# Cleanup of module-level helpers and of the semaphore allocation lines in `program`

A Trainium2 kernel in raw Bass, reviewed for correctness before it was run.

## The reference

~~~python
import jax, jax.numpy as jnp
from jax import lax
import numpy as np
D_MODEL = 1024
BATCH = 1
SEQ = 2048
DEPTH = 1
DEC_BATCH = 8
DEC_SEQ = 1
PAST_LEN = 4096
PAGE_SIZE = 128
HEAD_DIM = 64
N_MEM_HEADS = 4
D_MEM = N_MEM_HEADS * HEAD_DIM
D_ATT = D_MODEL // 2
N_ATT_HEADS = D_ATT // HEAD_DIM
N_KV_HEADS = 2
D_KV = N_KV_HEADS * HEAD_DIM
D_CONV = D_MODEL - D_ATT - D_MEM
N_CONV_GROUPS = D_CONV // HEAD_DIM
D_MIX = D_ATT + D_CONV + D_MEM
N_IDX_HEADS = 8
IDX_DIM = 64
TOPK_MAX = 256
CONV_WIDTH = 3
N_MEM = 256
ROPE_THETA = 10000.0
RMS_EPS = 1e-6
Q_BLOCK = 128
PROJ_SPLITS = (
    ("q", D_ATT), ("k", D_KV), ("v", D_KV), ("g_att", D_ATT),
    ("q_idx", N_IDX_HEADS * IDX_DIM), ("k_idx", IDX_DIM), ("w_idx", N_IDX_HEADS),
    ("u", D_CONV), ("b_conv", D_CONV), ("c_conv", D_CONV), ("g_conv", D_CONV),
    ("q_mem", D_MEM), ("g_mem", D_MEM),
)
D_IN_PROJ = sum(w for _, w in PROJ_SPLITS)
kernel_name = "hybrid_dsa_shortconv_memory_step"
def rms_norm(x, g):
    xf = x.astype(jnp.float32)
    y = xf * lax.rsqrt(jnp.mean(xf * xf, axis=-1, keepdims=True) + RMS_EPS)
    return (y * g.astype(jnp.float32)).astype(x.dtype)
def rope(x, pos):
    half = x.shape[-1] // 2
    inv = ROPE_THETA ** (-jnp.arange(half, dtype=jnp.float32) / half)
    ang = pos.astype(jnp.float32)[:, None] * inv[None, :]
    cos = jnp.cos(ang)[:, None, :]
    sin = jnp.sin(ang)[:, None, :]
    xf = x.astype(jnp.float32)
    x1, x2 = xf[..., :half], xf[..., half:]
    return jnp.concatenate([x1 * cos - x2 * sin, x2 * cos + x1 * sin], axis=-1).astype(x.dtype)
def split_proj(zz):
    out = {}
    off = 0
    for name, w in PROJ_SPLITS:
        out[name] = zz[..., off:off + w]
        off += w
    return out
def front(x, pos, g_pre, w_in):
    B, S, _ = x.shape
    z = split_proj(rms_norm(x, g_pre) @ w_in)
    q = rope(z["q"].reshape(B, S, N_ATT_HEADS, HEAD_DIM), pos)
    k = rope(z["k"].reshape(B, S, N_KV_HEADS, HEAD_DIM), pos)
    v = z["v"].reshape(B, S, N_KV_HEADS, HEAD_DIM)
    q_idx = rope(z["q_idx"].reshape(B, S, N_IDX_HEADS, IDX_DIM), pos)
    k_idx = rope(z["k_idx"].reshape(B, S, 1, IDX_DIM), pos)[:, :, 0]
    return z, q, k, v, q_idx, k_idx, z["w_idx"]
def indexer_scores(q_idx, w_idx, k_idx, valid):
    dots = jnp.einsum("bqhd,bld->bqhl", q_idx, k_idx, preferred_element_type=jnp.float32) * (IDX_DIM ** -0.5)
    s = jnp.einsum("bqh,bqhl->bql", w_idx.astype(jnp.float32) * (N_IDX_HEADS ** -0.5), jax.nn.relu(dots))
    return jnp.where(valid, s, -jnp.inf)
def attend_selected(q, k_sel, v_sel, valid):
    B, Q, H, D = q.shape
    qg = q.reshape(B, Q, N_KV_HEADS, H // N_KV_HEADS, D)
    s = jnp.einsum("bqhgd,bqnhd->bqhgn", qg, k_sel, preferred_element_type=jnp.float32) * (D ** -0.5)
    s = jnp.where(valid[:, :, None, None, :], s, -jnp.inf)
    p = jax.nn.softmax(s, axis=-1)
    o = jnp.einsum("bqhgn,bqnhd->bqhgd", p.astype(v_sel.dtype), v_sel)
    return o.reshape(B, Q, H * D)
def mem_kv(mem, g_memnorm, w_mem_kv):
    B, M, _ = mem.shape
    kv = rms_norm(mem, g_memnorm) @ w_mem_kv
    mk = kv[..., :D_MEM].reshape(B, M, N_MEM_HEADS, HEAD_DIM)
    mv = kv[..., D_MEM:].reshape(B, M, N_MEM_HEADS, HEAD_DIM)
    return mk, mv
def mem_attend(q_mem, mk, mv):
    B, S, _ = q_mem.shape
    q = q_mem.reshape(B, S, N_MEM_HEADS, HEAD_DIM)
    s = jnp.einsum("bqhd,bmhd->bhqm", q, mk, preferred_element_type=jnp.float32) * (HEAD_DIM ** -0.5)
    p = jax.nn.softmax(s, axis=-1)
    return jnp.einsum("bhqm,bmhd->bqhd", p.astype(mv.dtype), mv).reshape(B, S, D_MEM)
def short_conv(u_ext, conv_w):
    T = u_ext.shape[1] - (CONV_WIDTH - 1)
    out = conv_w[0] * u_ext[:, 0:T]
    for j in range(1, CONV_WIDTH):
        out = out + conv_w[j] * u_ext[:, j:j + T]
    return out
def merge(x, z, att, conv, mo, w_out, g_post):
    o = jnp.concatenate([att * jax.nn.silu(z["g_att"]),
                         conv * jax.nn.silu(z["g_conv"]),
                         mo * jax.nn.silu(z["g_mem"])], axis=-1) @ w_out
    return x + rms_norm(o, g_post)
def layer_prompt(x, mem, g_pre, w_in, conv_w, g_memnorm, w_mem_kv, w_out, g_post):
    B, S, _ = x.shape
    pos = jnp.arange(S, dtype=jnp.int32)
    z, q, k, v, q_idx, k_idx, w_idx = front(x, pos, g_pre, w_in)
    n_sel = min(TOPK_MAX, S // 4)
    nblk = S // Q_BLOCK
    def blocks(a):
        return a.reshape((B, nblk, Q_BLOCK) + a.shape[2:]).swapaxes(0, 1)
    def one_block(args):
        qb, qib, wb, tb = args
        valid = (pos[None, :] <= tb[:, None])[None]
        scores = indexer_scores(qib, wb, k_idx, valid)
        _, sel = lax.top_k(scores, n_sel)
        k_sel = jax.vmap(lambda kk, ii: kk[ii])(k, sel)
        v_sel = jax.vmap(lambda vv, ii: vv[ii])(v, sel)
        return attend_selected(qb, k_sel, v_sel, sel <= tb[None, :, None])
    att = lax.map(one_block, (blocks(q), blocks(q_idx), blocks(w_idx), pos.reshape(nblk, Q_BLOCK)))
    att = att.swapaxes(0, 1).reshape(B, S, D_ATT)
    u = z["c_conv"] * z["u"]
    u_ext = jnp.concatenate([jnp.zeros((B, CONV_WIDTH - 1, D_CONV), u.dtype), u], axis=1)
    conv = z["b_conv"] * short_conv(u_ext, conv_w)
    conv_state = u_ext[:, -(CONV_WIDTH - 1):]
    mk, mv = mem_kv(mem, g_memnorm, w_mem_kv)
    mo = mem_attend(z["q_mem"], mk, mv)
    y = merge(x, z, att, conv, mo, w_out, g_post)
    return y, k, v, k_idx, conv_state, mk, mv
def layer_sample(x, cache_k, cache_v, cache_kidx, mem_k, mem_v, conv_state, page_table,
                 g_pre, w_in, conv_w, w_out, g_post):
    B, T, _ = x.shape
    n_pages = page_table.shape[1]
    page = cache_k.shape[1]
    past = n_pages * page
    L = past + T
    pos = past + jnp.arange(T, dtype=jnp.int32)
    z, q, k, v, q_idx, k_idx, w_idx = front(x, pos, g_pre, w_in)
    kidx_past = cache_kidx[page_table].reshape(B, past, IDX_DIM)
    kidx_all = jnp.concatenate([kidx_past, k_idx], axis=1)
    key_pos = jnp.arange(L, dtype=jnp.int32)
    valid = (key_pos[None, :] <= pos[:, None])[None]
    scores = indexer_scores(q_idx, w_idx, kidx_all, valid)
    n_sel = min(TOPK_MAX, L // 4)
    _, sel = lax.top_k(scores, n_sel)
    in_past = (sel < past)[..., None, None]
    pg = jnp.clip(sel // page, 0, n_pages - 1)
    phys_page = jax.vmap(lambda pt, g: pt[g])(page_table, pg)
    row = phys_page * page + sel % page
    k_flat = cache_k.reshape(-1, N_KV_HEADS, HEAD_DIM)
    v_flat = cache_v.reshape(-1, N_KV_HEADS, HEAD_DIM)
    j_new = jnp.clip(sel - past, 0, T - 1)
    k_sel = jnp.where(in_past, k_flat[row], jax.vmap(lambda kk, jj: kk[jj])(k, j_new))
    v_sel = jnp.where(in_past, v_flat[row], jax.vmap(lambda vv, jj: vv[jj])(v, j_new))
    att = attend_selected(q, k_sel, v_sel, sel <= pos[None, :, None])
    u = z["c_conv"] * z["u"]
    u_ext = jnp.concatenate([conv_state.astype(u.dtype), u], axis=1)
    conv = z["b_conv"] * short_conv(u_ext, conv_w)
    new_conv_state = u_ext[:, -(CONV_WIDTH - 1):]
    mo = mem_attend(z["q_mem"], mem_k, mem_v)
    y = merge(x, z, att, conv, mo, w_out, g_post)
    return y, k, v, k_idx, new_conv_state
def setup_inputs(seed: int = 0) -> dict:
    key = jax.random.key(seed)
    ks = jax.random.split(key, 20)
    n_pages = PAST_LEN // PAGE_SIZE
    n_used = DEC_BATCH * n_pages
    n_pool = n_used + max(1, n_used // 4)
    f32 = jnp.float32
    nrm = lambda k, shape, s=1.0: (jax.random.normal(k, shape, f32) * s)
    page_table = jax.random.permutation(ks[10], n_pool)[:n_used].reshape(DEC_BATCH, n_pages).astype(jnp.int32)
    return {
        "x_prompt": nrm(ks[0], (BATCH, SEQ, D_MODEL)),
        "x_sample": nrm(ks[1], (DEC_BATCH, DEC_SEQ, D_MODEL)),
        "mem_prompt": nrm(ks[2], (BATCH, N_MEM, D_MODEL)),
        "cache_k": nrm(ks[3], (DEPTH, n_pool, PAGE_SIZE, N_KV_HEADS, HEAD_DIM)),
        "cache_v": nrm(ks[4], (DEPTH, n_pool, PAGE_SIZE, N_KV_HEADS, HEAD_DIM)),
        "cache_kidx": nrm(ks[5], (DEPTH, n_pool, PAGE_SIZE, IDX_DIM)),
        "cache_mem_k": nrm(ks[6], (DEPTH, DEC_BATCH, N_MEM, N_MEM_HEADS, HEAD_DIM)),
        "cache_mem_v": nrm(ks[7], (DEPTH, DEC_BATCH, N_MEM, N_MEM_HEADS, HEAD_DIM)),
        "state_conv": nrm(ks[8], (DEPTH, DEC_BATCH, CONV_WIDTH - 1, D_CONV)),
        "page_table": page_table,
        "g_pre": 1.0 + nrm(ks[11], (DEPTH, D_MODEL), 0.1),
        "w_in": nrm(ks[12], (DEPTH, D_MODEL, D_IN_PROJ), D_MODEL ** -0.5),
        "conv_w": nrm(ks[13], (DEPTH, CONV_WIDTH, D_CONV), CONV_WIDTH ** -0.5),
        "g_memnorm": 1.0 + nrm(ks[14], (DEPTH, D_MODEL), 0.1),
        "w_mem_kv": nrm(ks[15], (DEPTH, D_MODEL, 2 * D_MEM), D_MODEL ** -0.5),
        "w_out": nrm(ks[16], (DEPTH, D_MIX, D_MODEL), D_MIX ** -0.5),
        "g_post": 1.0 + nrm(ks[17], (DEPTH, D_MODEL), 0.1),
    }
def reference(x_prompt, x_sample, mem_prompt, cache_k, cache_v, cache_kidx, cache_mem_k, cache_mem_v,
              state_conv, page_table, g_pre, w_in, conv_w, g_memnorm, w_mem_kv, w_out, g_post):
    xp, xs = x_prompt, x_sample
    kp, vp, ip, cp, mkp, mvp = [], [], [], [], [], []
    ksm, vsm, ism, csm = [], [], [], []
    for l in range(DEPTH):
        xp, k_l, v_l, i_l, c_l, mk_l, mv_l = layer_prompt(
            xp, mem_prompt, g_pre[l], w_in[l], conv_w[l], g_memnorm[l], w_mem_kv[l], w_out[l], g_post[l])
        kp.append(k_l); vp.append(v_l); ip.append(i_l); cp.append(c_l); mkp.append(mk_l); mvp.append(mv_l)
        xs, k_s, v_s, i_s, c_s = layer_sample(
            xs, cache_k[l], cache_v[l], cache_kidx[l], cache_mem_k[l], cache_mem_v[l], state_conv[l],
            page_table, g_pre[l], w_in[l], conv_w[l], w_out[l], g_post[l])
        ksm.append(k_s); vsm.append(v_s); ism.append(i_s); csm.append(c_s)
    return (xp, xs,
            jnp.stack(kp), jnp.stack(vp), jnp.stack(ip), jnp.stack(cp), jnp.stack(mkp), jnp.stack(mvp),
            jnp.stack(ksm), jnp.stack(vsm), jnp.stack(ism), jnp.stack(csm))
_drawn_inputs = setup_inputs
def setup_inputs(seed=0):
    import zlib
    import numpy as np
    out = dict(_drawn_inputs(seed))
    spreads = {}
    factors = {}
    for name, (base, spread) in spreads.items():
        noise = np.random.default_rng([zlib.crc32(name.encode()), seed]).standard_normal(out[name].shape)
        drawn = base * np.exp(spread * noise) if base else spread * noise
        out[name] = __import__('jax').numpy.asarray(drawn.astype(out[name].dtype))
    for name, factor in factors.items():
        out[name] = (out[name] * factor).astype(out[name].dtype)
    return out
~~~

## The kernel before

This version passed the check below.

Parts that the change does not touch are left out, as marked.

~~~python
from contextlib import ExitStack
import concourse.bass as bass
from concourse import mybir
F32 = mybir.dt.float32
F32R = mybir.dt.float32r
BF16 = mybir.dt.bfloat16
I32 = mybir.dt.int32
U32 = mybir.dt.uint32
ALU = mybir.AluOpType
ACT = mybir.ActivationFunctionType
AX = mybir.AxisListType.X
P = 128
SEQ, D, HD = 2048, 1024, 64
NT = SEQ // P
KD = D // P
NH, NKV, NIH = 8, 2, 8
DB, PAGE, NPG, NPOOL = 8, 128, 32, 320
NMEM, NMH = 256, 4
TOPK = 256
EPS = 1e-6
NEG = -3.0e38
MASK = 1.0e30
PAST = NPG * PAGE
W_IN = 3400
W1_PARTS = ((0, 0, 768), (768, 1280, 1864), (1352, 1864, 2888))
W1 = 768 + 1608
Q0, K0, V0, QI0, KI0, WI0, U0, B0, C0, G0 = 0, 512, 640, 768, 1280, 1344, 1352, 1608, 1864, 2120
W2A = (768, 1280)
W2B = (2888, 3400)
IDX_SCALE_A = float(NIH) ** -0.5
IDX_SCALE_B = float(HD) ** -0.5
SCALE = float(HD) ** -0.5
class Chain:
    def __init__(self, eng, sem):
        self.eng, self.sem, self.base, self.n = eng, sem, 0, 0
    def at(self, base):
        self.base, self.n = base, 0
    def inc(self, ins):
        ins.then_inc(self.sem, 1)
        self.n += 1
    def wait(self):
        self.eng.wait_ge(self.sem, self.base + self.n)
    def link(self, ins):
        self.inc(ins)
        self.wait()
class Mem:
    pass
class Sems:
    pass
class Dram:
    pass
def ds(i, n=1):
    return bass.ds(i, n)
def pair16(q, p):
    return 8 * q + (16 - 8 * p)
def heads_of(ap, n):
    return ap.rearrange("p (h x d) -> p h x d", h=n, x=2)
def bcast(ap, n):
    return ap.unsqueeze(1).to_broadcast([ap.shape[0], n, ap.shape[1]])
CONST_PARTS = [
    [
    ("ident", 128),
    ("causal", 128),
    ("pow", 32),
    ("bit", 32),
    ], [
    ("cos", NT * 32),
    ("sin", NT * 64),
    ("cos_s", 32),
    ("sin_s", 64),
    ], [
    ("blk", 128),
    ("low", 128),
    ("sel", 2 * 128),
    ("seln", 2 * 64),
    ("diag8", 64),
    ("iota", 128),
    ("slot", 128),
    ("blk4", 4),
    ("newbias", 8),
    ("last", 1),
]]
CONST_AT = {name: (j, sum(n for _, n in part[:at]), n)
            for j, part in enumerate(CONST_PARTS) for at, (name, n) in enumerate(part)}
CONST_N = [sum(n for _, n in part) for part in CONST_PARTS]
def constants():
    import numpy as np
    c = [np.zeros((P, n), np.float32) for n in CONST_N]
    def put(name, a):
        j, at, n = CONST_AT[name]
        c[j][:a.shape[0], at:at + n] = a.reshape(a.shape[0], n)
    half = HD // 2
    inv = (10000.0 ** (-np.arange(half) / half)).astype(np.float32)
    def rope(pos):
        ang = pos.astype(np.float32)[:, None] * inv[None, :]
        cos, sin = np.cos(ang).astype(np.float32), np.sin(ang).astype(np.float32)
        return cos, np.concatenate([-sin, sin], 1)
    put("ident", np.eye(P, dtype=np.float32))
    cos, sin = rope(np.arange(SEQ))
    put("cos", cos.reshape(NT, P, half).transpose(1, 0, 2))
    put("sin", sin.reshape(NT, P, HD).transpose(1, 0, 2))
    put("causal", np.where(np.arange(P)[None, :] <= np.arange(P)[:, None], 0.0, NEG).astype(np.float32))
    put("pow", np.tile(2.0 ** (30 - np.arange(32, dtype=np.float32)), (P, 1)).astype(np.float32))
    bit = np.array([1 << (29 - n) if n < 30 else 0 for n in range(32)], np.int32)
    put("bit", np.tile(bit.view(np.float32), (P, 1)))
# ... lines 106 to 116 left out
    put("iota", np.tile(np.arange(1, 129, dtype=np.float32), (P, 1)))
    put("slot", np.tile(np.arange(PAGE, dtype=np.float32), (P, 1)))
# ... lines 119 to 122 left out
SEQ_S = NT + 2
LOOP = 6
def rows_of(s):
    return DB if isinstance(s, int) and s == SEQ_S else P
def a_sync(sp, m, s, io):
# ... lines 128 to 158 left out
    def tile(i, p):
# ... lines 160 to 174 left out
        for half in range(2):
# ... lines 176 to 178 left out
            if half == 0:
                sp.wait_ge(s.cm, i + 1)
                sp.dma_start(io.cm_s[ds(i)].rearrange("a p n -> (a p) n"),
                             m.mc[:].rearrange("p b n -> p (b n)")).then_inc(s.st_cm, 16)
# ... lines 183 to 230 left out
def a_act(act, m, s):
# ... lines 232 to 243 left out
    def tile(i, p):
        if not isinstance(i, int) or i + 2 <= NT:
            square(i + 4, p, rows_of(i + 4))
        act.wait_ge(s.zc_done, 2 * i + 1)
        if not isinstance(i, int) or i >= 1:
            act.wait_ge(s.zc_read, 2 * i - 1)
        act.activation(m.csb[:], m.pc[0][:, 256:512], ACT.Copy).then_inc(s.cact, 1)
        act.wait_ge(s.zc_done, 2 * i + 2)
        if not isinstance(i, int) or i >= 1:
            act.wait_ge(s.cm, i)
        act.activation(m.eg[:], m.pc[1][:, 256:512], ACT.Exp, scale=-1.0).then_inc(s.cact, 1)
        for g in range(6):
            act.wait_ge(s.qk_tr, 6 * i + g + 1)
# ... lines 257 to 272 left out
    for i in range(1 + 2 * LOOP, NT):
        tile(i, i % 2)
    act.wait_ge(s.zc_done, 2 * NT + 1)
    act.wait_ge(s.zc_read, 2 * NT)
    act.activation(m.csb[:, 0:16], m.pc[0][:, 16:32], ACT.Copy).then_inc(s.cact, 1)
    act.wait_ge(s.zc_done, 2 * NT + 2)
    act.wait_ge(s.cm, NT)
    act.activation(m.eg[:, 0:16], m.pc[1][:, 16:32], ACT.Exp, scale=-1.0).then_inc(s.cact, 1)
def a_vector(dve, m, s):
    ch = Chain(dve, s.dv)
# ... lines 283 to 289 left out
    def take_xt(q, p, n=P):
        gain = m.gm if isinstance(q, int) and q < 2 else m.gp
        if not isinstance(q, int) or q >= 4:
            dve.wait_ge(s.zc_done, 2 * q - 6)
            dve.wait_ge(s.st_xt[p], pair16(q - 4, p))
        elif q >= 2:
# ... lines 296 to 301 left out
    def rope(src, dst, tmp, h, cos, sin, free):
# ... lines 303 to 310 left out
        dve.tensor_tensor(t4[:, :, 1, :], s4[:, :, 0, :], s1, ALU.mult).then_inc(free, 1)
        dve.wait_ge(s.z_read, ch.z)
        ch.wait()
        ch.link(dve.tensor_tensor(dst, dst, tmp, ALU.add))
    def split(dst, src, done):
        ch.link(dve.tensor_copy(dst[0].bitcast(F32R), src))
        dve.tensor_tensor(dst[1], src, dst[0], ALU.subtract).then_inc(done, 1)
    PER = 28
    def conv(i, p):
        ue = m.ue
        dve.wait_ge(s.cact, 2 * i + 1)
        u = m.pc[0][:, 0:256].rearrange("p (b n) -> p b n", b=2)
        dve.tensor_tensor(ue[:, p, :, 2:P + 2], u, m.csb[:].rearrange("p (b n) -> p b n", b=2),
                          ALU.mult).then_inc(s.zc_read, 1)
        dve.wait_ge(s.zc_read, 2 * i + 1)
        ch.inc(dve.tensor_copy(ue[:, 1 - p, :, 0:2], ue[:, p, :, P:P + 2]))
        for j in range(3):
# ... lines 328 to 335 left out
            ch.wait()
        dve.wait_ge(s.cact, 2 * i + 2)
        cv = m.cv[:].rearrange("p b n -> p (b n)")
        ch.inc(dve.tensor_tensor(cv, m.pc[1][:, 0:256], cv, ALU.mult))
        ch.link(dve.tensor_scalar(m.eg[:], m.eg[:], 1.0, None, ALU.add))
        ch.link(dve.reciprocal(m.eg[:], m.eg[:]))
        dve.tensor_tensor(m.eg[:], m.pc[1][:, 256:512], m.eg[:], ALU.mult).then_inc(s.zc_read, 1)
        dve.wait_ge(s.zc_read, 2 * i + 2)
        if not isinstance(i, int) or i >= 1:
            dve.wait_ge(s.st_cm, 16 * i)
        dve.tensor_tensor(m.mc[:].rearrange("p b n -> p (b n)"), cv, m.eg[:], ALU.mult).then_inc(s.cm, 1)
    def tile(i, p):
        first = isinstance(i, int) and i == 0
# ... lines 349 to 352 left out
        sin = con("sin").rearrange("p (t d) -> p t d", t=NT)[:, ds(i), :].rearrange("p a d -> p (a d)")
        dve.wait_ge(s.z_done, 3 * i + 1)
        if not first:
            dve.wait_ge(s.qk_tr, 6 * i - 4)
        ch.z = 3 * i + 1
        rope(m.pz[0][:], m.ra[:], m.rb[:], NH, cos, sin, s.z_read)
        split([m.qhl[:, :, x, :] for x in range(2)], m.ra[:].rearrange("p (h d) -> p h d", h=NH), s.split)
        dve.wait_ge(s.z_done, 3 * i + 2)
        if not first:
            dve.wait_ge(s.qk_tr, 6 * i - 2)
# ... lines 363 to 383 left out
        ch.link(dve.tensor_copy(m.khl[:, :, 0, :, :].bitcast(F32R), k4))
        dve.tensor_tensor(m.khl[:, :, 1, :, :], k4, m.khl[:, :, 0, :, :], ALU.subtract).then_inc(s.split, 1)
        dve.wait_ge(s.z_done, 3 * i + 3)
        if not first:
            dve.wait_ge(s.qk_tr, 6 * i)
# ... lines 389 to 412 left out
    rb = m.rb[0:DB, :]
    dve.wait_ge(s.z_done, 3 * NT + 1)
    ch.z = 3 * NT + 1
    rope(z0, m.ds[:, 0:512], rb, NH, cos, sin, s.z_read)
    dve.wait_ge(s.z_done, 3 * NT + 2)
    ch.inc(dve.tensor_copy(m.ds[:, 1152:1280], z1[:, 128:256]))
    ch.inc(dve.tensor_scalar(m.ds[:, 1344:1352], z1[:, 320:328], IDX_SCALE_A, IDX_SCALE_B, ALU.mult, ALU.mult))
# ... lines 420 to 422 left out
    rope(z1[:, 256:320], m.ds[:, 1280:1344], rb[:, 128:192], 1, cos, sin, s.z_read)
    dve.wait_ge(s.z_done, 3 * NT + 3)
    ch.z = 3 * NT + 4
    rope(z2, m.ds[:, 512:1024], rb, NH, cos, sin, s.z_read)
    dve.sem_inc(s.ds_q, 3)
    dve.tensor_copy(m.xts[:], m.xt[:, SEQ_S % 2, :, 0:DB]).then_inc(s.xts, 1)
    dve.wait_ge(s.cact, 2 * NT + 1)
    c2 = m.csb[:, 0:16].rearrange("p (b n) -> p b n", b=2)
    dve.tensor_tensor(m.uds[:], m.pc[0][:, 0:16].rearrange("p (b n) -> p b n", b=2), c2,
# ... lines 432 to 445 left out
    ch.wait()
    dve.wait_ge(s.cact, 2 * NT + 2)
    cvs, e16 = m.cvs[:].rearrange("p b n -> p (b n)"), m.eg[:, 0:16]
    ch.link(dve.tensor_tensor(cvs, m.pc[1][:, 0:16], cvs, ALU.mult))
# ... lines 450 to 453 left out
def a_tensor(pe, m, s):
# ... lines 455 to 471 left out
    def tile(i, p):
# ... lines 473 to 476 left out
        else:
            pe.wait_ge(s.z_read, 3 * i - 2)
        if first:
            pe.wait_ge(s.w1_ld[0], 16)
        project(m.pz[0][:], p, Q0, K0).then_inc(s.z_done, 1)
        if first:
            pe.wait_ge(s.mem_ev, 4)
        else:
            pe.wait_ge(s.z_read, 3 * i - 1)
        project(m.pz[1][:, 0:256], p, K0, QI0)
        if first:
            pe.wait_ge(s.w1_ld[1], 16)
        project(m.pz[1][:, 256:328], p, KI0, U0).then_inc(s.z_done, 1)
        if not first:
            pe.wait_ge(s.z_read, 3 * i)
        project(m.pz[2][:], p, QI0, KI0).then_inc(s.z_done, 1)
        turn_x(i + 3, 1 - p, rows_of(i + 3))
        if first:
            pe.wait_ge(s.w1_ld[2], 16)
        for bank, cols in ((0, (U0, C0)), (1, (B0, G0))):
            if not first:
                pe.wait_ge(s.zc_read, 2 * i - 1 + bank)
            for j in range(4):
                lo = cols[j // 2] + (j % 2) * P
                for k in range(KD):
                    mm = pe.matmul(m.pc[bank][:, j * P:(j + 1) * P], m.w1[:, k, lo:lo + P],
                                   m.xt[:, p, k, :], start=(k == 0), stop=(k == KD - 1))
            mm.then_inc(s.zc_done, 1)
        for g in range(6):
            bank = g % 2
# ... lines 507 to 510 left out
            if g in (0, 2, 4):
                pe.wait_ge(s.split, 3 * i + g // 2 + 1)
            src = (m.qhl, m.khl, m.ihl)[g // 2]
            for j in range(4 if g != 3 else 2):
# ... lines 515 to 541 left out
    pe.wait_ge(s.xt_ev, 2 * SEQ_S + 2)
    pe.wait_ge(s.z_read, 3 * NT)
    project(m.pz[0][0:DB, :], p, Q0, K0, DB).then_inc(s.z_done, 1)
    project(m.pz[1][0:DB, 0:256], p, K0, QI0, DB)
    project(m.pz[1][0:DB, 256:328], p, KI0, U0, DB).then_inc(s.z_done, 1)
    project(m.pz[2][0:DB, :], p, QI0, KI0, DB).then_inc(s.z_done, 1)
    pe.wait_ge(s.zc_read, 2 * NT)
    for bank, cols in ((0, (U0, C0)), (1, (B0, G0))):
        for j in range(4):
            lo = cols[j // 2] + (j % 2) * P
            for k in range(KD):
                mm = pe.matmul(m.pc[bank][:, j * DB:(j + 1) * DB], m.w1[:, k, lo:lo + P],
                               m.xt[:, p, k, 0:DB], start=(k == 0), stop=(k == KD - 1))
        mm.then_inc(s.zc_done, 1)
    pe.wait_ge(s.sc_ld, 16)
    pe.wait_ge(s.mkt, 1)
# ... lines 558 to 560 left out
STEPS = range(1, NT + 1)
BITS = 31
MORE_ITS = 2
HEAD_ITS = (3, 1, 1, 0, 1, 0, 1, 0)
# ... lines 565 to 601 left out
def b_sync(sp, m, s, io):
# ... lines 603 to 612 left out
    def load_idx(i):
        if i > TOPK // P:
            sp.wait_ge(s.d_last, i - TOPK // P)
        sp.dma_start(m.qi[:].rearrange("p h n -> p (h n)").bitcast(F32), io.qt_s[1, i]).then_inc(s.qi_ld, 16)
    sp.dma_start(m.xt2.rearrange("p k n -> p (k n)"), io.xt_s[0]).then_inc(s.xt2_ld, 16)
    load_idx(TOPK // P)
    for k in range(KD):
# ... lines 620 to 623 left out
    for x in range(2):
        sp.dma_start(m.wo[:, 4 * x:4 * x + 4, :], wo[:, 4 * x:4 * x + 4, :]).then_inc(s.wo_ld, 16)
    sp.dma_start(m.gpost[:], io.g_post.to_broadcast([P, D])).then_inc(s.gp_ld, 16)
    for i in STEPS:
        j = i - 1
        if j >= 1:
            sp.wait_ge(s.y_done, j)
        sp.dma_start(m.mix[:, 4:6, :].rearrange("p b n -> p (b n)"), io.cm_s[j]).then_inc(s.cm_ld, 16)
        sp.wait_ge(s.z2_done, 2 * i)
        sp.dma_start(m.qa[:].rearrange("p h n -> p (h n)").bitcast(F32), io.qt_s[0, j]).then_inc(s.qa_ld, 16)
        if j >= 1:
            sp.wait_ge(s.y_sum, j)
            sp.dma_start(io.y_prompt[0, (j - 1) * P:j * P], m.y[:]).then_inc(s.st_y, 16)
        sp.dma_start(m.xres[:], io.x_prompt[0, j * P:(j + 1) * P]).then_inc(s.xr_ld, 16)
        if indexed(i + 2):
            load_idx(i + 2)
        if j + 1 < NT:
            sp.wait_ge(s.s_last, i)
            sp.dma_start(m.xt2.rearrange("p k n -> p (k n)"), io.xt_s[j + 1]).then_inc(s.xt2_ld, 16)
    sp.wait_ge(s.y_norm, NT - 1)
    sp.dma_start(m.con[2][:], io.con[2]).then_inc(s.c_loads, 16)
    sp.dma_start(m.dsx[:], io.ds_s).then_inc(s.c_loads, 16)
    sp.wait_ge(s.y_sum, NT)
    sp.dma_start(io.y_prompt[0, (NT - 1) * P:NT * P], m.y[:]).then_inc(s.st_y, 16)
    sp.wait_ge(s.st_y, 16 * NT)
def b_pool(pool, m, s, io):
# ... lines 650 to 655 left out
    for j in range(NT):
        if j == NT - 1:
            pool.wait_ge(s.s_last, NT)
            gather_pages(pool, m, s, io, range(4))
        pool.wait_ge(s.y_sq, j + 1)
        if j >= 1:
            pool.wait_ge(s.y_norm, j)
        n = 3 * j
        pool.tensor_tensor(m.yms[:], m.yss[:], m.rms_con2[:, 0:1], ALU.mult).then_inc(s.yms, 1)
        pool.wait_ge(s.yms, n + 1)
        pool.tensor_tensor(m.yms[:], m.yms[:], m.rms_con2[:, 1:2], ALU.add).then_inc(s.yms, 1)
        pool.wait_ge(s.yms, n + 2)
        pool.tensor_tensor(m.yrs[:], m.yms[:], m.rms_con2[:, 2:3], ALU.pow).then_inc(s.yms, 1)
        pool.wait_ge(s.y_norm, j + 1)
# ... lines 670 to 727 left out
def b_vector(dve, m, s):
# ... lines 729 to 808 left out
    for i in STEPS:
# ... lines 810 to 879 left out
        dve.tensor_tensor(m.att.rearrange("p (h d) -> p h d", h=NH), m.obank.rearrange("p (h d) -> p h d", h=NH),
                          m.l[:].unsqueeze(2).to_broadcast([P, NH, HD]), ALU.mult).then_inc(s.att, 1)
        slot, num, _, _ = turns.of[("ta", j)]
        dve.wait_ge(s.t_done, num)
# ... lines 884 to 905 left out
def b_tensor(pe, m, s):
# ... lines 907 to 969 left out
    for i in STEPS:
        j = i - 1
        pairs = [(c, hp) for c in chunks(width(i + 1), 512) for hp in range(4)] if indexed(i + 1) else []
        if pairs:
            pe.wait_ge(s.qi_ld, 16 * (i + 2 - TOPK // P))
        for n in range(max(8, len(pairs))):
            if n < len(pairs):
# ... lines 977 to 980 left out
            if n < 8:
                if n == 0:
                    pe.wait_ge(s.xt2_ld, 16 * (j + 1))
                gate_block(j, n)
        slot = slot_of(scores, ("M", j))
# ... lines 986 to 990 left out
        mm.then_inc(s.s_done, 1)
        pe.wait_ge(s.qa_ld, 16 * (j + 1))
        scores_of(j, 0)
        pe.wait_ge(s.mem_exp, j + 1)
        if j >= 1:
            pe.wait_ge(s.y_norm, j)
        ahead = 2 if width(j) <= 1024 else 1
        if ahead == 2:
# ... lines 999 to 1026 left out
        times_values(j, *before)
        pe.wait_ge(s.cm_ld, 16 * (j + 1))
        pe.wait_ge(s.t_dve, 4 * j + 3)
        if j == 0:
            pe.wait_ge(s.wo_ld, 32)
        pe.wait_ge(s.att, j + 1)
        turn_group(("ta", j), m.att, 0, 4)
        pe.wait_ge(s.gated, j + 1)
        project_out(1, (4, 5, 6, 7, 0, 1, 2, 3), 4, 3)
        project_out(0, (4, 5, 6, 7, 0, 1, 2, 3), 4, 3).then_inc(s.y_done, 1)
PIECES = 8
QSLOT = PAGE // 4
GROUPS = 2 * PAGE // 4
NW = PAGE + 1
def c_sync(sp, m, s, io):
# ... lines 1042 to 1044 left out
    sp.wait_ge(s.k_tr, 4 * PIECES)
    sp.dma_start(m.xs[:], io.x_sample.rearrange("b t d -> (b t) d")).then_inc(s.c_xres, 16)
    sp.wait_ge(s.c_ysum, 1)
    sp.dma_start(io.y_sample.rearrange("b t d -> (b t) d"), m.ys[:]).then_inc(s.st_ys, 16)
    sp.wait_ge(s.st_ys, 16)
def gather_pages(pool, m, s, io, pieces):
    pages = io.cache_kidx[0].rearrange("n (q r) d -> (n q) (r d)", q=4)
    pool.wait_ge(s.c_idx, 1)
    for n in pieces:
        g, q = n // 4, n % 4
# ... lines 1055 to 1059 left out
def c_pool(pool, m, s, io):
    gather_pages(pool, m, s, io, range(4, PIECES))
    keys = io.cache_k[0].rearrange("n r h d -> (n r) (h d)")
    values = io.cache_v[0].rearrange("n r h d -> (n r) (h d)")
    pool.wait_ge(s.c_places, 1)
    for src, dst, loaded in ((keys, m.kg, s.kg_ld), (values, m.vg, s.vg_ld)):
        for b in range(DB):
            for x in range(2):
                pool.indirect_dma_start(out=dst[:, x, b, :], out_offset=None, in_=src,
                                        in_offset=bass.IndirectOffsetOnAxis(ap=m.place[:, x, b:b + 1], axis=0)
                                        ).then_inc(loaded, 16)
    pool.wait_ge(s.c_ysq, 1)
    c = m.rms_con2
    pool.tensor_tensor(m.yms[0:DB], m.yss[0:DB], c[0:DB, 0:1], ALU.mult).then_inc(s.c_ms, 1)
    pool.wait_ge(s.c_ms, 1)
    pool.tensor_tensor(m.yms[0:DB], m.yms[0:DB], c[0:DB, 1:2], ALU.add).then_inc(s.c_ms, 1)
    pool.wait_ge(s.c_ms, 2)
    pool.tensor_tensor(m.yrs[0:DB], m.yms[0:DB], c[0:DB, 2:3], ALU.pow).then_inc(s.c_yrs, 1)
def c_act(act, m, s):
    for n in range(4 * PIECES):
# ... lines 1080 to 1082 left out
        act.activation(m.kt[:, n % 2, :], m.bank[1 + n % 2][:], ACT.Copy).then_inc(s.k_ev, 1)
    act.wait_ge(s.c_z, 1)
    act.activation(m.gates[:, 0:32], m.bank[0][:, 256:288], ACT.Exp, scale=-1.0).then_inc(s.c_zcopy, 1)
    act.activation(m.gates[:, 32:48], m.bank[0][:, 304:320], ACT.Exp, scale=-1.0).then_inc(s.c_zcopy, 1)
    for n in range(8):
        act.wait_ge(s.mk_tr, n + 1)
        act.activation(m.mkts[:, 4 * n:4 * n + 4, :].rearrange("p b n -> p (b n)"), m.bank[1 + n % 2][:],
                       ACT.Copy).then_inc(s.mk_ev, 1)
    act.wait_ge(s.c_st, 1)
    act.activation(m.mst[:], m.bank[7][:, 0:64], ACT.Copy).then_inc(s.c_stc, 1)
# ... lines 1093 to 1095 left out
    act.wait_ge(s.c_pt3, 1)
    act.activation(m.mpt[:], m.bank[7][:, 320:384], ACT.Copy).then_inc(s.c_ptc, 1)
    for n in range(4):
        act.wait_ge(s.kg_tr, n + 1)
        act.activation(m.kgt[:, 4 * n:4 * n + 4, :].rearrange("p b n -> p (b n)"), m.bank[1 + n % 2][:],
                       ACT.Copy).then_inc(s.kg_ev, 1)
    act.wait_ge(s.c_st, 2)
    act.activation(m.st[:], m.bank[6][:, 0:128], ACT.Copy).then_inc(s.c_stc, 1)
# ... lines 1104 to 1106 left out
    act.wait_ge(s.c_pt3, 2)
    act.activation(m.ptr[:], m.bank[6][:, 0:128], ACT.Copy).then_inc(s.c_ptc, 1)
    act.activation(m.ptn[:], m.bank[6][0:DB, 128:192], ACT.Copy).then_inc(s.c_ptc, 1)
    act.wait_ge(s.c_y, 1)
    act.activation(m.cysq[:], m.ybank[0:DB, :], ACT.Square, accum_out=m.yss[0:DB]).then_inc(s.c_ysq, 1)
def c_prepare(dve, m, s):
    ch = Chain(dve, s.dv3)
    con = m.part
    dve.wait_ge(s.c_loads, 16 * 2)
    x = m.dsx
    qidx = x[:, 512:1024].rearrange("b (h d) -> b h d", h=NIH)
# ... lines 1118 to 1146 left out
def c_vector(dve, m, s, ch):
    con = m.part
    def signal(sem):
        ch.wait()
        dve.sem_inc(sem, 1)
    dve.wait_ge(s.c_small, 1)
    small = m.bank[0]
    for par in range(2):
# ... lines 1155 to 1234 left out
    ch.link(dve.tensor_tensor(m.rank[:], m.run3[:, :, 0:PAGE], m.gt[:, :, 0:PAGE], ALU.mult))
    dve.wait_ge(s.c_zcopy, 2)
    ch.inc(dve.memset(m.qmb[:], 0.0))
    ch.link(dve.tensor_scalar(m.gates[:], m.gates[:], 1.0, None, ALU.add))
# ... lines 1239 to 1257 left out
    for n in range(GROUPS):
# ... lines 1259 to 1269 left out
        if n >= 4:
            dve.wait_ge(s.oh_used, n - 3)
        dve.tensor_tensor(m.oh[:, n % 4, :, :], m.iota[:],
                          m.rankb[:, g, slot:slot + 4].unsqueeze(2).to_broadcast([P, 4, P]),
                          ALU.is_equal).then_inc(s.oh, 1)
    dve.wait_ge(s.c_rank, 1)
    pl = m.bank[5][:, 64:112].rearrange("p (x n c) -> p x n c", x=2, c=3)
    ch.link(dve.tensor_copy(m.plc[:], pl))
# ... lines 1278 to 1287 left out
    ch.link(dve.tensor_scalar(m.bn[:, 256:264], con("newbias")[0:64], m.nsc[:], MASK, ALU.add, ALU.mult))
    dve.wait_ge(s.c_ot, 1)
    mo = m.bank[7][:, 384:416].rearrange("p (b x e) -> p x b e", b=DB, x=2)
    gm = m.gates[:, 32:48].rearrange("p (x b) -> p x b", x=2)
# ... lines 1292 to 1303 left out
    signal(s.c_prn)
    dve.wait_ge(s.c_ot, 2)
    ot = m.bank[5][:, 128:192].rearrange("p (b h) -> p h b", h=NH)
    for kv in range(2):
# ... lines 1308 to 1313 left out
    signal(s.c_attT)
    dve.wait_ge(s.c_yrs, 1)
    dve.wait_ge(s.c_xres, 16)
    ch.link(dve.scalar_tensor_tensor(out=m.ys[:], in0=m.ybank[0:DB, :], scalar=m.yrs[0:DB], in1=m.gpost[0:DB, :],
                                     op0=ALU.mult, op1=ALU.mult))
    ch.inc(dve.tensor_tensor(m.ys[:], m.ys[:], m.xs[:], ALU.add))
    signal(s.c_ysum)
def c_tensor(pe, m, s):
# ... lines 1322 to 1324 left out
    small = m.bank[0]
    pe.wait_ge(s.c_row, 1)
    for h in range(NIH):
        pe.transpose(small[:, 8 * h:8 * h + 8], m.qd[:, h, :, :].rearrange("b a d -> b (a d)"), id8)
# ... lines 1329 to 1335 left out
    for g in range(2):
        mm = pe.matmul(small[:, 200 + g:201 + g], sel[:, g, :], m.snew[:], start=True, stop=True)
    mm.then_inc(s.c_small, 1)
    pe.wait_ge(s.c_qb, 1)
    def key_products(n):
        pe.wait_ge(s.k_ev, n + 1)
# ... lines 1342 to 1362 left out
    for it in range(BITS + 1):
        pe.wait_ge(s.cnt_in, it + 1)
        pe.matmul(tot, con("blk"), m.cn[:], start=True, stop=True).then_inc(s.cnt_out, 1)
        for n in range(3 * it, min(3 * it + 3, 8 * KD)):
# ... lines 1367 to 1369 left out
            if n == 8 * KD - 1:
                mm.then_inc(s.c_z, 1)
        n = it - 3 * KD
        if 0 <= n < 8:
            if n == 0:
                pe.wait_ge(s.c_mk, 16 * DB)
                pe.wait_ge(s.k_ev, 4 * PIECES)
            if n >= 2:
                pe.wait_ge(s.mk_ev, n - 1)
            for x in range(4):
                t, hp = x // 2, x % 2
                mm = pe.transpose(m.bank[1 + n % 2][:, x * P:(x + 1) * P], m.mk[:, n, t, hp * P:(hp + 1) * P], ident)
            mm.then_inc(s.mk_tr, 1)
    pe.wait_ge(s.c_sel, 1)
    pe.matmul(m.bank[5][:, 4:6], con("blk"), m.cn[:], start=True, stop=True)
    pe.matmul(m.bank[5][:, 6:8], con("low"), m.ce[:], start=True, stop=True).then_inc(s.c_off, 1)
    pe.wait_ge(s.c_rank_ready, 1)
    for g in range(2):
        pe.matmul(m.bank[5][0:64, 10:11], con("seln")[:, 64 * g:64 * g + 64], m.nsel[:, g:g + 1], start=(g == 0),
                  stop=(g == 1))
    pe.matmul(m.bank[5][:, 8:10], con("low"), m.cn[:], start=True, stop=True).then_inc(s.c_off2, 1)
    pl = m.bank[5][:, 64:112]
    pe.wait_ge(s.c_ranked, 1)
    pe.matmul(pl, m.zb[:, 0:P], m.zb[:, 0:48], start=True, stop=False, skip_group_check=True)
    pl4 = pl.rearrange("p (x g n) -> p g x n", x=2, g=2)
    pe.wait_ge(s.c_qm, 1)
    pe.wait_ge(s.mk_ev, 8)
    for n in range(GROUPS):
        slot, g = (n // 2) * 4, n % 2
        pe.wait_ge(s.oh, n + 1)
        for v in range(4):
            mm = pe.matmul(pl4[:, g, :, :], m.oh[:, n % 4, v, :],
                           m.ids2[:, g, slot + v:slot + v + 1, :, :].rearrange("p a x n -> p (a x) n"),
                           start=False, stop=False, skip_group_check=True)
        mm.then_inc(s.oh_used, 1)
        if n < 4 * DB:
            b, t, hp = n // 4, n // 2 % 2, n % 2
# ... lines 1407 to 1422 left out
        if n >= GROUPS - 2 * DB:
            if n == GROUPS - 2 * DB:
                pe.wait_ge(s.c_ptc, 1)
                pe.wait_ge(s.c_mv, 16 * DB)
            b, hp = (n - GROUPS + 2 * DB) // 2, n % 2
            at = 4 * b + 2 * hp
# ... lines 1429 to 1431 left out
            if n == GROUPS - 1:
                mm.then_inc(s.c_ot, 1)
    pe.wait_ge(s.oh_used, GROUPS)
    pe.sem_inc(s.c_rank, 1)
    pe.wait_ge(s.kg_ld, 16 * 2 * DB)
    for n in range(4):
        if n >= 2:
            pe.wait_ge(s.kg_ev, n - 1)
        for x in range(4):
            t = 4 * n + x
            mm = pe.transpose(m.bank[1 + n % 2][:, x * P:(x + 1) * P], m.kg[:, t // 8, t % 8, :], ident)
        mm.then_inc(s.kg_tr, 1)
    pe.wait_ge(s.kg_ev, 4)
    for x in range(2):
        for b in range(DB):
            at = 64 * x + 8 * b
            pe.matmul(m.bank[6][:, at:at + 8], m.kgt[:, 8 * x + b, :], m.qbk[:, b, :], start=True, stop=True)
    qbk = m.qbk[:].rearrange("p b h -> p (b h)")
    pe.matmul(m.bank[6][0:DB, 128:192], m.knt[:], qbk, start=True, stop=True).then_inc(s.c_st, 1)
    pe.wait_ge(s.c_stc, 3)
    for x in range(2):
        pe.transpose(m.bank[6][0:64, 192 + P * x:192 + P * x + P], m.st[:, 64 * x:64 * x + 64], ident)
    pe.transpose(m.bank[6][0:64, 448:456], m.stn[:], id8).then_inc(s.c_sc, 1)
    pe.wait_ge(s.c_prn, 2)
    for x in range(2):
        pe.transpose(m.bank[6][:, 64 * x:64 * x + 64], m.ps[:, P * x:P * x + P], ident[0:64, 0:64])
    pe.transpose(m.bank[6][0:DB, 128:192], m.ps[:, 256:264], ident[0:64, 0:64]).then_inc(s.c_pt3, 1)
    pe.wait_ge(s.c_ptc, 3)
    def project_out(parts, first, last):
        for x in range(2):
            for k in parts:
                mm = pe.matmul(m.ybank[0:DB, 512 * x:512 * x + 512], m.mixs[:, k, :],
                               m.wo[:, k, 512 * x:512 * x + 512], start=(k == first), stop=(k == last))
        return mm
    project_out((4, 5, 6, 7), 4, 3)
    ot = m.bank[5][:, 128:192]
    pe.wait_ge(s.vg_ld, 16 * 2 * DB)
    pe.matmul(ot, m.dsx[:, 1152:1280], m.ptn[:], start=True, stop=False, skip_group_check=True)
    for b in range(DB):
        for x in range(2):
            mm = pe.matmul(ot[:, 8 * b:8 * b + 8], m.vg[:, x, b, :], m.ptr[:, 64 * x + 8 * b:64 * x + 8 * b + 8],
                           start=False, stop=False, skip_group_check=True)
    mm.then_inc(s.c_ot, 1)
    pe.wait_ge(s.c_attT, 1)
    project_out((0, 1, 2, 3), 4, 3).then_inc(s.c_y, 1)
OUTS = ["y_prompt", "y_sample", "k_prompt", "v_prompt", "kidx_prompt", "conv_prompt", "mem_k", "mem_v",
        "k_sample", "v_sample", "kidx_sample", "conv_sample"]
def program(nc, io):
    m, s = Mem(), Sems()
    m.nc = nc
    def sb(stack, name, shape, dt=F32):
        return stack.enter_context(nc.sbuf_tensor("sb_" + name, shape, dt))
    with ExitStack() as keep:
        def sems(names):
            return [keep.enter_context(nc.semaphore("s_" + name)) for name in names.split()]
        s.con, s.wm_ld, s.x_sq, s.ms, s.rstd, s.pconst, s.xn = sems("con wm_ld x_sq ms rstd pconst xn")
        s.xt_tr, s.xt_ev, s.mem_mm, s.mem_ev, s.mem_tr, s.mkt, s.dv = sems("xt_tr xt_ev mem_mm mem_ev mem_tr mkt dv")
        s.z_done, s.z_read, s.zc_done, s.zc_read, s.cact, s.cm, s.split = sems("z_done z_read zc_done zc_read cact cm split")
        s.qk_tr, s.qk_ev, s.kv, s.st_kv, s.st_cm, s.sc_ld, s.sc_tr = sems("qk_tr qk_ev kv st_kv st_cm sc_ld sc_tr")
        s.ds_q, s.ds_u, s.st_ds, s.xts, s.out, s.a_done, s.z2_done = sems("ds_q ds_u st_ds xts out a_done z2_done")
        s.s_last, s.d_last, s.xt2_ld, s.qa_ld, s.qi_ld, s.wo_ld, s.gp_ld = sems("s_last d_last xt2_ld qa_ld qi_ld wo_ld gp_ld")
        s.cm_ld, s.xr_ld, s.y_done, s.y_sum, s.y_sq, s.y_norm, s.yms = sems("cm_ld xr_ld y_done y_sum y_sq y_norm yms")
        s.st_y, s.pv, s.t_act, s.t_dve, s.t_done, s.s_done = sems("st_y pv t_act t_dve t_done s_done")
        s.acc, s.relu, s.zact, s.gated, s.mmax, s.mem_exp, s.nb = sems("acc relu zact gated mmax mem_exp nb")
        s.exp, s.masked, s.mo_done, s.mo, s.att, s.dv2, s.b_done = sems("exp masked mo_done mo att dv2 b_done")
        s.dv3, s.k_tr, s.k_ev, s.k_mm, s.d_rd, s.cnt_in, s.cnt_out = sems("dv3 k_tr k_ev k_mm d_rd cnt_in cnt_out")
        s.oh, s.oh_used, s.mk_tr, s.mk_ev, s.kg_tr, s.kg_ev, s.kg_ld = sems("oh oh_used mk_tr mk_ev kg_tr kg_ev kg_ld")
        s.c_ms, s.st_ys, s.zln, s.vg_ld, s.pt_ld = sems("c_ms st_ys zln vg_ld pt_ld")
        s.x_ld, s.st_xt, s.st_q = sems("x_ld0 x_ld1"), sems("st_xt0 st_xt1"), sems("st_q0 st_q1")
        s.w_ld, s.k_ld, s.w1_ld = ([keep.enter_context(nc.semaphore(f"s_{name}{k}")) for k in range(n)]
                          for name, n in (("w_ld", KD), ("k_ld", 4), ("w1_ld", 3)))
        s.c_ranked, s.c_loads, s.c_xres, s.c_mk, s.c_mv, s.c_idx, s.c_row = sems("c_ranked c_loads c_xres c_mk c_mv c_idx c_row")
        s.c_small, s.c_qb, s.c_rank_ready, s.c_rank, s.c_places, s.c_z, s.c_zcopy = sems("c_small c_qb c_rank_ready c_rank c_places c_z c_zcopy")
        s.c_qm, s.c_st, s.c_stc, s.c_sc, s.c_pr, s.c_prn, s.c_pt3 = sems("c_qm c_st c_stc c_sc c_pr c_prn c_pt3")
        s.c_ptc, s.c_ot, s.c_attT, s.c_y, s.c_ysq, s.c_yrs, s.c_ysum = sems("c_ptc c_ot c_attT c_y c_ysq c_yrs c_ysum")
        s.c_sel, s.c_off, s.c_off2, s.c_exp = sems("c_sel c_off c_off2 c_exp")
        m.con = [sb(keep, "con", [P, CONST_N[0]])]
        def part(name):
            j, at, n = CONST_AT[name]
            return m.con[j][:, at:at + n]
        m.part = part
        m.widx = sb(keep, "widx", [P, NT, NIH])
        m.gp, m.gm = sb(keep, "gp", [P, KD]), sb(keep, "gm", [P, KD])
        m.ptab = sb(keep, "ptab", [P, 2], I32)
        m.ptf = sb(keep, "ptf", [P, 2])
        m.pidx = sb(keep, "pidx", [P, 4, 2], U32)
        m.xts = sb(keep, "xts", [P, KD, DB])
        m.cvs = sb(keep, "cvs", [P, 2, DB])
        with ExitStack() as c:
            m.kp = sb(c, "kp", [P, 4, QSLOT * HD])
            m.mkts = m.kp[:, 0:2, :].rearrange("p a (b n) -> p (a b) n", n=P)
            m.kgt = m.kp[:, 2, :].rearrange("p (b n) -> p b n", n=P)
            m.ys, m.xs = (m.kp[0:DB, 3, D * x:D * x + D] for x in range(2))
            m.kg, m.vg = sb(c, "kg", [P, 2, DB, P]), sb(c, "vg", [P, 2, DB, P])
            m.kt = sb(c, "kt", [P, 2, 512])
            m.oh = sb(c, "oh", [P, 4, 4, P], BF16)
            m.ids2 = m.kp[:, 2:4, :].rearrange("p a n -> p (a n)")[:, 0:2 * PAGE * 12].bitcast(BF16).rearrange(
                "p (g s x n) -> p g s x n", g=2, s=PAGE, x=2)
        with ExitStack() as early:
            m.wm = sb(early, "wm", [P, KD, 512])
        m.ks = sb(keep, "ks", [P, 6, SEQ], F32R)
        m.v = sb(keep, "v", [P, NT, NKV * HD])
        m.mkt = sb(keep, "mkt", [P, 2, NMEM])
        m.mkv = sb(keep, "mkv", [P, 2, 256])
        with ExitStack() as a:
            m.con.append(sb(a, "cona", [P, CONST_N[1]]))
            m.w1 = sb(a, "w1", [P, KD, W1])
            m.x = sb(a, "x", [P, 2, D])
            m.xn = sb(a, "xn", [P, D])
            m.mkk = sb(a, "mkk", [P, 2, 256])
            m.sqj = sb(a, "sqj", [P, D], BF16)
            m.xt = sb(a, "xt", [P, 2, KD, P])
            m.ra, m.rb = sb(a, "ra", [P, 512]), sb(a, "rb", [P, 512])
            m.qhl, m.ihl = sb(a, "qhl", [P, NH, 2, HD]), sb(a, "ihl", [P, NIH, 2, HD])
            m.kr, m.khl = sb(a, "kr", [P, 3, HD]), sb(a, "khl", [P, 3, 2, 2, HD])
            m.cw = sb(a, "cw", [P, 3, 2])
            m.csb, m.eg = sb(a, "csb", [P, 256]), sb(a, "eg", [P, 256])
            m.ue = sb(a, "ue", [P, 2, 2, P + 2])
            m.cv, m.mc = sb(a, "cv", [P, 2, P]), sb(a, "mc", [P, 2, P])
            m.qt = sb(a, "qt", [P, 2, NH, P], F32R)
# ... lines 1552 to 1651 left out
        psum = keep.enter_context(nc.psum_tensor("psum", [P, 4096], F32))
# ... lines 1653 to 1668 left out
        def _(pool):
            a_pool(pool, m, s)
            b_pool(pool, m, s, io)
            pool.wait_ge(s.y_sum, NT)
            pool.sem_inc(s.b_done, 1)
            pool.wait_ge(s.b_done, 5)
            c_pool(pool, m, s, io)
        @block.scalar
        def _(act):
            a_act(act, m, s)
            b_act(act, m, s)
            act.wait_ge(s.y_sq, NT)
            act.sem_inc(s.b_done, 1)
            act.wait_ge(s.b_done, 5)
            c_act(act, m, s)
        @block.vector
        def _(dve):
            a_vector(dve, m, s)
            decode = b_vector(dve, m, s)
            dve.wait_ge(s.y_norm, NT)
            dve.sem_inc(s.b_done, 1)
            dve.wait_ge(s.b_done, 5)
            c_vector(dve, m, s, decode)
        @block.tensor
        def _(pe):
            a_tensor(pe, m, s)
            b_tensor(pe, m, s)
            pe.wait_ge(s.y_done, NT)
            pe.sem_inc(s.b_done, 1)
            pe.wait_ge(s.b_done, 5)
            c_tensor(pe, m, s)
def kernel(**inputs):
# ... lines 1701 to 1705 left out
    def given(name, a=None):
        a = np.ascontiguousarray(inputs[name] if a is None else a)
        arrays["in_" + name] = a
        return nc.dram_tensor("in_" + name, a.shape, mybir.dt.from_np(a.dtype), kind="ExternalInput").ap()
    def result(name, *shape):
        return nc.dram_tensor("out_" + name, shape, F32, kind="ExternalOutput").ap()
    def scratch(name, *shape):
        return nc.dram_tensor(name, shape, F32, kind="Internal").ap()
# ... lines 1714 to 1751 left out
~~~

## The change

The edit tidies the source and leaves the emitted program unchanged. It drops the small broadcast helper `bcast`, and it breaks seven long semaphore allocation statements after the equals sign with a backslash so that they fit a line limit. Names, order and number of semaphores stay as they were, so every engine's instruction stream is meant to be identical to the version before.

~~~diff
--- before.py
+++ after.py
@@ -54,10 +54,8 @@
 def pair16(q, p):
     return 8 * q + (16 - 8 * p)
 def heads_of(ap, n):
     return ap.rearrange("p (h x d) -> p h x d", h=n, x=2)
-def bcast(ap, n):
-    return ap.unsqueeze(1).to_broadcast([ap.shape[0], n, ap.shape[1]])
 CONST_PARTS = [
     [
     ("ident", 128),
     ("causal", 128),
@@ -1485,26 +1483,33 @@
         def sems(names):
             return [keep.enter_context(nc.semaphore("s_" + name)) for name in names.split()]
         s.con, s.wm_ld, s.x_sq, s.ms, s.rstd, s.pconst, s.xn = sems("con wm_ld x_sq ms rstd pconst xn")
         s.xt_tr, s.xt_ev, s.mem_mm, s.mem_ev, s.mem_tr, s.mkt, s.dv = sems("xt_tr xt_ev mem_mm mem_ev mem_tr mkt dv")
-        s.z_done, s.z_read, s.zc_done, s.zc_read, s.cact, s.cm, s.split = sems("z_done z_read zc_done zc_read cact cm split")
+        s.z_done, s.z_read, s.zc_done, s.zc_read, s.cact, s.cm, s.split = \
+            sems("z_done z_read zc_done zc_read cact cm split")
         s.qk_tr, s.qk_ev, s.kv, s.st_kv, s.st_cm, s.sc_ld, s.sc_tr = sems("qk_tr qk_ev kv st_kv st_cm sc_ld sc_tr")
         s.ds_q, s.ds_u, s.st_ds, s.xts, s.out, s.a_done, s.z2_done = sems("ds_q ds_u st_ds xts out a_done z2_done")
-        s.s_last, s.d_last, s.xt2_ld, s.qa_ld, s.qi_ld, s.wo_ld, s.gp_ld = sems("s_last d_last xt2_ld qa_ld qi_ld wo_ld gp_ld")
-        s.cm_ld, s.xr_ld, s.y_done, s.y_sum, s.y_sq, s.y_norm, s.yms = sems("cm_ld xr_ld y_done y_sum y_sq y_norm yms")
+        s.s_last, s.d_last, s.xt2_ld, s.qa_ld, s.qi_ld, s.wo_ld, s.gp_ld = \
+            sems("s_last d_last xt2_ld qa_ld qi_ld wo_ld gp_ld")
+        s.cm_ld, s.xr_ld, s.y_done, s.y_sum, s.y_sq, s.y_norm, s.yms = \
+            sems("cm_ld xr_ld y_done y_sum y_sq y_norm yms")
         s.st_y, s.pv, s.t_act, s.t_dve, s.t_done, s.s_done = sems("st_y pv t_act t_dve t_done s_done")
         s.acc, s.relu, s.zact, s.gated, s.mmax, s.mem_exp, s.nb = sems("acc relu zact gated mmax mem_exp nb")
         s.exp, s.masked, s.mo_done, s.mo, s.att, s.dv2, s.b_done = sems("exp masked mo_done mo att dv2 b_done")
         s.dv3, s.k_tr, s.k_ev, s.k_mm, s.d_rd, s.cnt_in, s.cnt_out = sems("dv3 k_tr k_ev k_mm d_rd cnt_in cnt_out")
-        s.oh, s.oh_used, s.mk_tr, s.mk_ev, s.kg_tr, s.kg_ev, s.kg_ld = sems("oh oh_used mk_tr mk_ev kg_tr kg_ev kg_ld")
+        s.oh, s.oh_used, s.mk_tr, s.mk_ev, s.kg_tr, s.kg_ev, s.kg_ld = \
+            sems("oh oh_used mk_tr mk_ev kg_tr kg_ev kg_ld")
         s.c_ms, s.st_ys, s.zln, s.vg_ld, s.pt_ld = sems("c_ms st_ys zln vg_ld pt_ld")
         s.x_ld, s.st_xt, s.st_q = sems("x_ld0 x_ld1"), sems("st_xt0 st_xt1"), sems("st_q0 st_q1")
         s.w_ld, s.k_ld, s.w1_ld = ([keep.enter_context(nc.semaphore(f"s_{name}{k}")) for k in range(n)]
                           for name, n in (("w_ld", KD), ("k_ld", 4), ("w1_ld", 3)))
-        s.c_ranked, s.c_loads, s.c_xres, s.c_mk, s.c_mv, s.c_idx, s.c_row = sems("c_ranked c_loads c_xres c_mk c_mv c_idx c_row")
-        s.c_small, s.c_qb, s.c_rank_ready, s.c_rank, s.c_places, s.c_z, s.c_zcopy = sems("c_small c_qb c_rank_ready c_rank c_places c_z c_zcopy")
+        s.c_ranked, s.c_loads, s.c_xres, s.c_mk, s.c_mv, s.c_idx, s.c_row = \
+            sems("c_ranked c_loads c_xres c_mk c_mv c_idx c_row")
+        s.c_small, s.c_qb, s.c_rank_ready, s.c_rank, s.c_places, s.c_z, s.c_zcopy = \
+            sems("c_small c_qb c_rank_ready c_rank c_places c_z c_zcopy")
         s.c_qm, s.c_st, s.c_stc, s.c_sc, s.c_pr, s.c_prn, s.c_pt3 = sems("c_qm c_st c_stc c_sc c_pr c_prn c_pt3")
-        s.c_ptc, s.c_ot, s.c_attT, s.c_y, s.c_ysq, s.c_yrs, s.c_ysum = sems("c_ptc c_ot c_attT c_y c_ysq c_yrs c_ysum")
+        s.c_ptc, s.c_ot, s.c_attT, s.c_y, s.c_ysq, s.c_yrs, s.c_ysum = \
+            sems("c_ptc c_ot c_attT c_y c_ysq c_yrs c_ysum")
         s.c_sel, s.c_off, s.c_off2, s.c_exp = sems("c_sel c_off c_off2 c_exp")
         m.con = [sb(keep, "con", [P, CONST_N[0]])]
         def part(name):
             j, at, n = CONST_AT[name]
~~~

## The check

The check is the build for the chip, then a run in the instruction-level simulator with its race detector on. The run must end, and the outputs must be finite and agree with the reference within bounds. The ways it can end:

A. it passes
B. a data race: two accesses to the same memory (SBUF, PSUM or DRAM) that nothing orders, a PSUM bank conflict among them
C. a semaphore race: a wait that different increments can meet, or an increment or clear that is not ordered with a wait and can change what the wait sees
D. deadlock or hang: instructions wait on each other for ever, whether the build finds the cycle, the simulator stops, or the run times out
E. NaN or inf turns up in an output or on the way
F. wrong values: finite, but they differ from the reference by more than the check allows
G. a read of memory that was never written or still holds another tile's data, or an access out of bounds
H. the build refuses the kernel: no space, an operand or instruction that the hardware rules do not allow, or a check of the builder such as low-precision accumulation
I. the chip stops the program with an error

## The review, before the run

The edit touches two kinds of text: seven tuple assignments in `program`, and the definition of `bcast`. No engine function, tile shape, wait or increment is edited. A new fault therefore needs a renamed, reordered or lost semaphore, or a name that no longer resolves.

**Semaphore tuples.** Each wrapped statement becomes `targets = \` followed by `sems("...")`. A backslash at the line end continues the logical line, and the indentation of the next line is then irrelevant.

Targets against names, in order:
- `z_done z_read zc_done zc_read cact cm split`: seven and seven, same order.
- `s_last d_last xt2_ld qa_ld qi_ld wo_ld gp_ld`: seven and seven.
- `cm_ld xr_ld y_done y_sum y_sq y_norm yms`: seven and seven.
- `oh oh_used mk_tr mk_ev kg_tr kg_ev kg_ld`: seven and seven.
- `c_ranked c_loads c_xres c_mk c_mv c_idx c_row`: seven and seven.
- `c_small c_qb c_rank_ready c_rank c_places c_z c_zcopy`: seven and seven.
- `c_ptc c_ot c_attT c_y c_ysq c_yrs c_ysum`: seven and seven.

A swap inside one tuple would have cross-wired two semaphores silently, and there is none. The order of the statements is kept, so the allocation order on the `keep` stack is kept too. The total comes to 141 semaphores, counting the `w_ld`, `k_ld` and `w1_ld` lists as 8 + 4 + 3. That is below the 256 that the Trainium skill's overview gives per NeuronCore, of which some are reserved.

**Counts on the affected semaphores, sampled.**
- `conv` raises `zc_read` twice per tile and waits for `2 * i + 1` and `2 * i + 2`. ScalarE raises `cact` twice per tile against the same two values.
- `oh` is a ring of four slots. The vector engine waits `oh_used >= n - 3` from `n = 4`, so slot `n % 4` is free when it is rewritten.
- Pool issues 8 x 2 key gathers of 16 each, and the tensor engine waits for `16 * 2 * DB` = 256 on `kg_ld`.
- `c_ysq`, `c_yrs` and `c_ysum` form a one-shot chain from ScalarE through Pool and VectorE to the output store.

None of these lines moved, and the preceding version passed with the race detector on.

**Memory.** No `sbuf_tensor` or `psum_tensor` line changes. The overlays, such as `m.mkts` and `m.ids2` inside `m.kp`, keep their offsets. Bank assignments, accumulation flags, bitcasts and DMA shapes are untouched. No new uninitialised read, bank conflict or capacity problem can come from this edit.

**Numerics.** No operand, scale or dtype changes, so outputs should be bit-identical.

**The removed helper, least trusted.** `bcast` inserted a dimension at axis 1 and broadcast it. Any remaining call that the build executes would raise a NameError while the program is being built, before the simulator runs. No visible line calls it.

The broadcasts that can be seen are written in place, for example `m.l[:].unsqueeze(2).to_broadcast([P, NH, HD])` and `m.rankb[:, g, slot:slot + 4].unsqueeze(2).to_broadcast([P, 4, P])`.

The natural candidate for a call is the sine operand `s1` in `rope`. It must be spread over `h` heads, and its definition lies in the lines left out. The diff has only two hunks, so no caller was rewritten in this step. Either the helper was already dead or the build stops.

A cleanup that also wraps lines to a limit fits the removal of a definition that had no callers left. The other helper, `heads_of`, stays although no visible line calls it either. So the lack of visible callers is weak evidence alone, but the selective removal points to a check for unused names.

Chances: A 93%, B 0.5%, C 0.5%, D 0.5%, E 0.2%, F 0.5%, G 0.3%, H 4.3%, I 0.2%.

Forecast: A

## The result

The version passed the check.

## Which parts matter

Each of these was run through the same check:

- the change without its part at lines 1489 to 1493 (from `s.z_done, s.z_read, s.zc_done, s.zc_read, s.cact, s.cm, s.split = sems`) of the kernel before: passed the check
- the change without its part at lines 1498 to 1498 (from `s.oh, s.oh_used, s.mk_tr, s.mk_ev, s.kg_tr, s.kg_ev, s.kg_ld = sems("o`) of the kernel before: passed the check
- the change without its part at lines 1503 to 1506 (from `s.c_ranked, s.c_loads, s.c_xres, s.c_mk, s.c_mv, s.c_idx, s.c_row = se`) of the kernel before: passed the check

## Why

The edit changes how Python source is laid out and removes one function. It changes no call on an engine, no `sbuf_tensor` or `psum_tensor` line and no wait or increment. The verdict rests on two places.

**The semaphore statements.** Seven assignments now read `targets = \` with `sems("...")` on the next line. The backslash joins the two lines into the same statement. Each still has seven targets and seven names, in the old order, so `s.z_done` to `s.c_ysum` are bound to the same handles, allocated in the same sequence on `keep`. The total of 141 semaphores in the printed allocation statements is unchanged and lies below the 256 that the skill's overview page states for a NeuronCore, of which some are reserved.

Because the handles are the same, the orderings of the passing version carry over. In `conv`, `dve.wait_ge(s.zc_read, 2 * i + 1)` and `dve.wait_ge(s.zc_read, 2 * i + 2)` still meet two increments per tile. The four-slot ring in `m.oh` is still held by `dve.wait_ge(s.oh_used, n - 3)`. The tensor engine still waits for `16 * 2 * DB` = 256 on `kg_ld`, which is 8 x 2 gathers of 16.

The runs agree. The parts at lines 1489 to 1493, at line 1498 and at lines 1503 to 1506 between them hold all seven wrapped statements. Leaving out any one part, so that its statements keep the unwrapped form, also passed. Wrapped and unwrapped forms are therefore both accepted.

Slips that would have broken this place (not run):
- A missing backslash, or a character after it, is a syntax error.
- A dropped or added name makes the unpacking fail on a count mismatch.
- A target written twice leaves another attribute unset, and its first use fails while the program is built.

Exchanging two targets within one of these seven statements would not have broken it by itself. Every visible use takes the handle from the attribute, as in `s.oh_used`, so each attribute would still hold one semaphore of its own, merely under the other one's name.

**The removed helper.** `bcast` took an access pattern and returned `ap.unsqueeze(1).to_broadcast(...)`. A remaining call on any path that the build executes would raise a NameError before simulation. The lines left out could have held such a call, for instance the definition of `s1` in `rope`. The full change, which includes the removal, passed the check. So no executed path of the build needs the removed `bcast`.

**What the evidence does not settle.** No run isolates the removal and none leaves it out; it is part of the whole change and of each of the three partial runs. A call inside a branch that the build never takes would not show. That the emitted program is identical, instruction for instruction, follows from reading the diff; no comparison of the two builds is shown.

## On a chip

A simulator pass is no run on a chip, and no chip run is shown for either version. By the code, the edit alters no instruction, address or semaphore count, so whatever was open on hardware for the version before is equally open here.

## The review in hindsight

The forecast of A was right. Two steps decided it: matching the targets and names of each of the seven statements, and singling out `bcast` as the thing left, once the statements matched, that could stop the build. The review put most of the remaining doubt on H for the right reason, since the possible callers lay in lines left out.

One statement in it is wrong: "A swap inside one tuple would have cross-wired two semaphores silently". In all visible code the handle of a semaphore is taken from its attribute on `s`. Exchanging two targets gives each attribute a different handle, but still a handle of its own, and every wait and increment moves with it. The slips that matter are a wrong count, a duplicated target or a missing attribute, and these fail loudly in Python. The review's match of targets against names, in number and in order, rules those out, so the error did not affect the forecast.

The sampled trip counts on `zc_read`, `oh` and `kg_ld` are correct, but the edit could not have changed them.

## What to carry to other kernels

In a cleanup that rewraps allocation statements, compare the number of targets with the number of names, look for duplicates, and confirm that the allocation order is kept. If the handles are the same and no line that emits an instruction, a wait or an increment has changed or moved, nor any loop, condition, call, helper or constant that such a line depends on, the waits and increments are those of the version before. For a removed helper, the open question is whether any path executed by the build still calls it, and a run of the whole change answers that for executed paths only.
